# A change to a kernel

A Trainium2 kernel in raw Bass. Each change is traced through the code before it is run; then its result is given, and at the end why.

## The inputs

From the reference program:

~~~python
D_MODEL = 1024
BATCH = 1
SEQ = 1024
DEPTH = 1
MEM_LEN = 256
C_CONV = D_MODEL
CONV_WIDTH = 31
SB_HEADS = 16
SB_HEAD_DIM = D_MODEL // SB_HEADS
D_ATT = SB_HEADS * SB_HEAD_DIM
N_BRANCHES = 2
D_IN = 2 * C_CONV + 3 * D_ATT + N_BRANCHES * D_MODEL
Q_BLOCK = 128
XA_HEADS = 4
XA_HEAD_DIM = D_MODEL // XA_HEADS
PEER_HEADS = 8
PEER_KEYS = 128
PEER_EXPERTS = PEER_KEYS * PEER_KEYS
PEER_QDIM = 256
PEER_HALF = PEER_QDIM // 2
PEER_TOPK = 16
TOK_BLOCK = 128
EPS = 1e-6
kernel_name = "hybrid_conv_stickbreak_peer_block"
_drawn_inputs = setup_inputs
def setup_inputs(seed: int = 0) -> dict:
    key = jax.random.key(seed)
    ks = jax.random.split(key, 26)
    def nrm(k, shape, scale):
        return jax.random.normal(k, shape, jnp.float32) * scale
    def gain(k, shape):
        return 1.0 + 0.01 * jax.random.normal(k, shape, jnp.float32)
    L = DEPTH
    return {
        "x": nrm(ks[0], (BATCH, SEQ, D_MODEL), 1.0),
        "mem": nrm(ks[1], (BATCH, MEM_LEN, D_MODEL), 1.0),
        "norm_mix_g": gain(ks[2], (L, D_MODEL)),
        "w_in": nrm(ks[3], (L, D_MODEL, D_IN), D_MODEL ** -0.5),
        "b_gate": nrm(ks[4], (L, N_BRANCHES * D_MODEL), 0.1),
        "conv_dw_w": nrm(ks[5], (L, CONV_WIDTH, C_CONV), CONV_WIDTH ** -0.5),
        "conv_dw_b": nrm(ks[6], (L, C_CONV), 0.02),
        "conv_ln_g": gain(ks[7], (L, C_CONV)),
        "conv_ln_b": nrm(ks[8], (L, C_CONV), 0.02),
        "w_conv_out": nrm(ks[9], (L, C_CONV, D_MODEL), C_CONV ** -0.5),
        "w_attn_out": nrm(ks[10], (L, D_ATT, D_MODEL), D_ATT ** -0.5),
        "w_out": nrm(ks[11], (L, D_MODEL, D_MODEL), D_MODEL ** -0.5),
        "norm_xattn_g": gain(ks[12], (L, D_MODEL)),
        "norm_mem_g": gain(ks[13], (L, D_MODEL)),
        "w_xq": nrm(ks[14], (L, D_MODEL, D_MODEL), D_MODEL ** -0.5),
        "w_xkv": nrm(ks[15], (L, D_MODEL, 2 * D_MODEL), D_MODEL ** -0.5),
        "w_xo": nrm(ks[16], (L, D_MODEL, D_MODEL), D_MODEL ** -0.5),
        "norm_ffn_g": gain(ks[17], (L, D_MODEL)),
        "w_peer_q": nrm(ks[18], (L, D_MODEL, PEER_HEADS * PEER_QDIM), D_MODEL ** -0.5),
        "peer_sub_keys": nrm(ks[19], (L, 2, PEER_KEYS, PEER_HALF), PEER_HALF ** -0.5),
        "peer_u": nrm(ks[20], (L, PEER_EXPERTS, D_MODEL), D_MODEL ** -0.5),
        "peer_v": nrm(ks[21], (L, PEER_EXPERTS, D_MODEL), PEER_HEADS ** -0.5),
        "norm_final_g": gain(ks[22], (D_MODEL,)),
    }
def setup_inputs(seed=0):
    import zlib
    import numpy as np
    out = dict(_drawn_inputs(seed))
    spreads = {}
    factors = {'norm_mix_g': 4.025,
     'conv_ln_g': 5.307,
     'conv_ln_b': 3.843,
     'norm_xattn_g': 8.0,
     'norm_mem_g': 8.0,
     'norm_ffn_g': 26.352,
     'norm_final_g': 31.792}
    for name, (base, spread) in spreads.items():
        noise = np.random.default_rng([zlib.crc32(name.encode()), seed]).standard_normal(out[name].shape)
        drawn = base * np.exp(spread * noise) if base else spread * noise
        out[name] = __import__('jax').numpy.asarray(drawn.astype(out[name].dtype))
    for name, factor in factors.items():
        out[name] = (out[name] * factor).astype(out[name].dtype)
    return out
~~~

## The kernel

This version passes the check below. Parts that the changes do not touch are left out, as marked.

~~~python
from contextlib import ExitStack
import numpy as np
import concourse.bass as bass
from concourse import mybir
P = 128
D = 1024
T = 1024
M = 256
NC = D // P
NT = T // P
H = 512
TAPS = 31
# ... lines 13 to 18 left out
XH = 4
PH = 8
KEYS = 128
# ... lines 22 to 25 left out
GT = 3
HALF = (384, 256)
TD = sum(HALF)
DENSE = (slice(0, HALF[0]), slice(HALF[0], TD))
ND = NT - GT
# ... lines 31 to 33 left out
SLOTS = 8
F32 = mybir.dt.float32
F32R = mybir.dt.float32r
F16 = mybir.dt.float16
# ... lines 38 to 41 left out
ds = bass.ds
class Phase:
    def __init__(self, nc, tag):
        self.nc, self.tag, self.tensors, self.sems = nc, tag, ExitStack(), []
    def __enter__(self):
        return self
    def sb(self, name, shape, dt=F32):
        return self.tensors.enter_context(self.nc.sbuf_tensor(f"{self.tag}_{name}", shape, dt))
    def at(self, name, shape, dt, offset):
        return self.nc.alloc_sbuf_tensor_at(f"{self.tag}_{name}", shape, dt, offset=offset)
    def ps(self, name, shape):
        return self.tensors.enter_context(self.nc.psum_tensor(f"{self.tag}_{name}", shape, F32))
    def sem(self, name, start=0):
        self.sems.append(self.nc.alloc_semaphore(name=f"{self.tag}_{name}"))
        if start:
            self.nc.gpsimd.sem_inc(self.sems[-1], start)
        return self.sems[-1]
# ... lines 59 to 66 left out
    def __init__(self, m, name, n, room=None):
        self.mean, self.inv, self.rstd = room or [m.sb(f"{name}_{what}", [P, n])[:] for what in ("mean", "inv", "rstd")]
        self.step = m.sem(f"{name}_step")
        self.logged = m.sem(f"{name}_logged")
        self.rooted = m.sem(f"{name}_rooted")
        self.made = m.sem(f"{name}_made")
# ... lines 73 to 93 left out
    def __init__(self, m, sq, total, out):
        self.sq, self.total, self.out = sq, total, out
        self.made, self.added, self.done = m.sem("sq_made"), m.sem("sq_added"), m.sem("sq_summed")
# ... lines 97 to 108 left out
    def sum(self, nc, pe, ones):
        pe.wait_ge(self.added, NC)
        for h in range(2):
            mm = nc.tensor.matmul(self.out[:, h], ones, self.total[:, h * H:h * H + H], start=True, stop=True)
        mm.then_inc(self.done, 1)
def three_pass(nc, out, terms, first=True, last=True):
# ... lines 115 to 120 left out
    def __init__(self, nc, m, buffers, ready=0, loads=0):
        self.nc = nc
        self.raw, self.hi, self.lo = buffers
        self.loaded = [m.sem(f"w_loaded{s}", start=16 * loads) for s in range(2)]
        self.hi_made, self.lo_made = m.sem("whi_made", start=ready), m.sem("wlo_made", start=ready)
# ... lines 126 to 128 left out
    def load(self, sync, stream, n, slot, first=False):
# ... lines 130 to 135 left out
    def split_low(self, pool, n, slot):
        pool.wait_ge(self.hi_made, n + 1)
        self.nc.gpsimd.tensor_tensor(self.lo[:, slot], self.raw[:, slot], self.hi[:, slot].bitcast(F32), ALU.subtract
                                     ).then_inc(self.lo_made, 1)
# ... lines 140 to 142 left out
def mixer_phase(nc, carry, front, wide, weights, y_total, gates, xT, gain, wstream, w_next, conv_w, y_out, attn_out, gate_out, gate_consts):
    with Phase(nc, "mix") as m:
# ... lines 145 to 147 left out
        NG = len(GROUPS)
        NB = NG // 2
# ... lines 150 to 165 left out
        rest = m.sb("rest", [P, P], F32R)
# ... lines 167 to 184 left out
        x_loaded = [m.sem(f"x_loaded{i}") for i in range(4)]
# ... lines 186 to 236 left out
        def halves(place):
            return range(place * 2 * NG // PLACES, (place + 1) * 2 * NG // PLACES) if place < PLACES else ()
# ... lines 239 to 257 left out
        part = room[:, 6:8]
        ATTN_HIGH_AT = {i: i - 1 for i in range(1, NC)}
        ATTN_LOW_AT = {i: i - 2 for i in range(2, NC + 1)}
        NEXT_AT = (1, 9)
# ... lines 262 to 704 left out
    def __init__(self, m, at):
        self.at = at
        self.gate = m.at("gate", [P, 2, T], F32, at)
        self.gb = m.at("gate_b", [P, 2 * NC], F32, at + 9728)
        self.lng, self.lnb = [m.at(name, [P, NC], F32, at + 9792 + 32 * i) for i, name in enumerate(("ln_g", "ln_b"))]
class Memory:
    SIZE = 29 * 1024
    def __init__(self, nc, m):
        self.at = at = (nc.sbuf_base + 31) // 32 * 32
        self.hi, self.lo = [m.at(f"mem_{part}", [P, NC, M], F32R, at + 8192 * i) for i, part in enumerate(("hi", "lo"))]
        self.w_raw = m.at("w_raw2", [P, NC, P], F32, at + 16384)
        self.w_hi, self.w_lo = [m.at(f"w_{part}2", [P, NC, P], F32R, at + 20480 + 4096 * i) for i, part in enumerate(("hi", "lo"))]
        self.ones = m.at("ones", [P, P], F32, at + 28672)
        self.gain, self.mem_gain = [m.at(name, [P, NC], F32, at + 29184 + 32 * i) for i, name in enumerate(("gain", "mem_gain"))]
# ... lines 719 to 730 left out
        part = front[:, 8192:10240].rearrange("p (b t) -> p b t", b=2)
# ... lines 732 to 738 left out
        banks = carry
# ... lines 740 to 748 left out
        g_loaded = [m.sem(f"g_loaded{s}", start=16) for s in range(2)]
        gbn_made, opened = m.sem("gbn_made"), m.sem("opened")
        product = m.sem("product")
# ... lines 752 to 754 left out
        x_loaded, x_stored = m.sem("x_loaded"), m.sem("x_stored")
# ... lines 756 to 979 left out
            def low(k0, k1):
                for k in range(k0, k1):
                    dve.wait_ge(zhi_made, k + 1)
                    nc.vector.tensor_tensor(zlo[:, k], xy[:, k], zhi[:, k].bitcast(F32), ALU.subtract).then_inc(zlo_made, 1)
# ... lines 984 to 1039 left out
def cross_attention_phase(nc, carry, front, wide, weights, memory, pairs, x_in, wstream, x_out, pairs_in, keysT, ffn_gain):
    with Phase(nc, "xattn") as m:
        HC = NC // XH
        MT = M // P
        S = NT // 2
        STEPS = XH * S
# ... lines 1046 to 1053 left out
        SLOTS = [(w.raw[:, 0], w.hi[:, 0], w.lo[:, 0], w.loaded[0]), (w.raw[:, 1], w.hi[:, 1], w.lo[:, 1], w.loaded[1]),
                 (memory.w_raw, memory.w_hi, memory.w_lo, w_loaded2)]
# ... lines 1056 to 1072 left out
        last_stored, made, sum_done = m.sem("last_stored"), m.sem("made"), m.sem("sum_done")
# ... lines 1074 to 1127 left out
        def _(pool):
            nc.gpsimd.memset(pairs.ones[:], 1.0).then_inc(ones_made, 1)
            nc.gpsimd.affine_select(out=ident[:], in_=ones[:], pattern=[[-1, P]], compare_op=ALU.is_equal, fill=0.0,
                                    base=0, channel_multiplier=1).then_inc(made, 1)
# ... lines 1132 to 1147 left out
        def _(pe):
# ... lines 1149 to 1159 left out
            for n in range(KV):
                w.ready(pe, n)
                pe.wait_ge(bank_read, n + 1)
                _, high, low, _ = SLOTS[slot_of(n)]
                for k in range(NC):
                    mm = three_pass(nc, gemm[:, n % 2, 0:M], [(high[:, k], low[:, k], mhi[:, k], mlo[:, k])],
                                    first=(k == 0), last=(k == NC - 1))
# ... lines 1167 to 1170 left out
            def project(n, slot, made=None):
                w.ready(pe, n)
                for h in range(2):
                    pe.wait_ge(bank_read, n * 2 + (h + 1 - KV))
                    hs = slice(h * H, h * H + H)
                    for k in range(NC):
                        if made and h == 0:
                            pe.wait_ge(made[0], made[1](k))
                        mm = three_pass(nc, gemm[:, h], [(w.hi[:, slot, k], w.lo[:, slot, k], hhi[:, k, hs], hlo[:, k, hs])],
                                        first=(k == 0), last=(k == NC - 1))
# ... lines 1181 to 1230 left out
        def _(act):
# ... lines 1232 to 1234 left out
            def values(k):
                act.wait_ge(v_turned, k + 1)
                nc.scalar.activation(v[:, :, k * P:k * P + P], turned[:, k % 2, :, 0:P], ACT.Copy).then_inc(v_made, 1)
# ... lines 1238 to 1378 left out
class PairBuffers:
    SIZE = 43 * 1024
    def __init__(self, m, at):
        KB = 1024
        self.at = at
        self.raw_low, self.raw = [m.at(name, [P, 4, D], dt, at + 48 * KB) for name, dt in (("raw_low", F32R), ("raw", F32))]
        self.hi = m.at("pair_hi", [P, 4, D], F32R, at + 64 * KB)
        self.ones, self.ident = [m.at(name, [P, P], F32, at + 88 * KB + 512 * i) for i, name in enumerate(("pair_ones", "pair_ident"))]
        self.keys = m.at("keys", [P, 2, KEYS], F32, at + 89 * KB)
        self.gain = m.at("ffn_gain", [P, NC], F32, at + 90 * KB)
class Picks:
    def __init__(self, m, at, front_at):
        KB = 1024
        places = [at + x * KB for x in (80, 84, 16, 20, 24, 28, 0, 12)]
        self.slots = [m.at(f"urow{s}", [P, D], F32, place) for s, place in enumerate(places)]
        self.h = m.at("picked_h", [P, GT, D], F32, at + 35 * KB)
        self.x = m.at("picked_x", [P, GT, D], F32, at + 16 * KB)
        self.rows = [m.at(f"rows{t}", [P, PH * TOPK], U32, at + (5632, 7680, 34304)[t]) for t in range(GT)]
        kept_at = front_at + 16 * TD
        self.coef = m.at("coef", [P, GT, PH * TOPK], F32, kept_at)
        self.row = m.at("row", [P, GT, PH * TOPK], U32, kept_at + GT * PH * TOPK * 4)
        self.small_at = at + 101888
class TileProducts:
    def __init__(self, m, nc, pairs, h_hi, h_lo, out, pairs_in):
        self.nc, self.out, self.pairs_in = nc, out, pairs_in
        self.h_hi, self.h_lo = h_hi, h_lo
        m.sb("tiles", [P, 12 * 1024])
        assert (nc.sbuf_base + 31) // 32 * 32 == pairs.at + 48 * 1024
        m.sb("pairs", [P, pairs.SIZE // 4])
        self.raw_low, self.raw, self.hi = pairs.raw_low, pairs.raw, pairs.hi
        self.ps = m.ps("products", [P, 4, H])
        self.loaded = [m.sem(f"tile_loaded{s}", start=16) for s in range(4)]
        self.hi_made, self.lo_made = m.sem("tile_hi_made", start=4), m.sem("tile_lo_made", start=4)
        self.done = m.sem("product_done")
# ... lines 1413 to 1424 left out
    def low(self, dve, x, s):
        dve.wait_ge(self.hi_made, x + 1)
        self.nc.vector.tensor_tensor(self.raw_low[:, s], self.raw[:, s], self.hi[:, s].bitcast(F32), ALU.subtract
                                     ).then_inc(self.lo_made, 1)
# ... lines 1429 to 1439 left out
    def product(self, pe, x, s, h, width):
        if h == 0:
            pe.wait_ge(self.lo_made, x + 1)
        pe.wait_ge(self.read, x * 2 + (h - 3))
        bank = 2 * (s % 2) + h
        mm = three_pass(self.nc, self.ps[:, bank, 0:width], [self.term(s, h, k, width) for k in range(NC)])
        mm.then_inc(self.done, 1)
# ... lines 1447 to 1461 left out
def select_phase(nc, h_hi, h_lo, front, pairs, tiles, picks, tail_stored, x_out, pairs_in, a_out, x2t, u_stream, u_rows):
    with Phase(nc, "select") as m:
        K = TOPK
        KINDS = pair_kinds()
        N = len(KINDS)
# ... lines 1467 to 1502 left out
        made = m.sem("made")
# ... lines 1504 to 1541 left out
        def _(sync):
            sync.dma_start(x_out[:, NC - 1], xT[:, NC - 1]).then_inc(x_stored, 16)
            u = 0
            for n, kind in enumerate(KINDS):
                for c in range(2):
# ... lines 1547 to 1552 left out
                    if n == N - 2 and c == 0:
                        sync.dma_start(tiles.raw[0][:], u_stream[0]).then_inc(ahead_loaded, 16)
                    if kind is None:
                        sync.wait_ge(pr.read, 2 * x + 2)
                        sync.dma_start(a_out[u], pr.dense(c)).then_inc(pr.freed[c] if n < N - 1 else tail_stored, 16)
                        u += 1
            for c in range(2):
                sync.wait_ge(pr.freed[c], 16 * (N - 1) + 1)
            sync.wait_ge(ahead_loaded, 16)
        @block.gpsimd
        def _(pool):
# ... lines 1564 to 1569 stand in the diff
                if k == 0:
# ... lines 1571 to 1713 left out
        def _(dve):
            tt, ts = nc.vector.tensor_tensor, nc.vector.tensor_single_scalar
# ... lines 1716 to 1720 left out
            for h in range(2):
                dve.wait_ge(norms[h].made, 1)
            def h_low(k):
                dve.wait_ge(hhi_made, k + 1)
# ... lines 1725 to 1731 stand in the diff
                    dve.wait_ge(x_stored, 16)
                nc.vector.scalar_tensor_tensor(out=xT[:, k], in0=xT[:, k], scalar=g_sb[:, k:k + 1], in1=rstd,
                                               op0=ALU.mult, op1=ALU.mult).then_inc(h_made, 1)
# ... lines 1735 to 1739 left out
            def gates(hd):
# ... lines 1741 to 1821 left out
            def rows(hd):
# ... lines 1823 to 1839 left out
            def body(hd, first, last):
# ... lines 1841 to 1843 left out
                def low(place):
                    ahead = tile_of(hd, 0)[0] + 1 + 2 * PAIRS[hd] * (place + 1) // 12
                    for x in range(low_at[0], ahead):
                        pr.low(dve, x, x % 4)
                    low_at[0] = max(low_at[0], ahead)
# ... lines 1849 to 1933 left out
            for t in range(GT):
                tt(picks.coef[:, t], dots_of[:, t], res[:, 2, ND + t].rearrange("p h k -> p (h k)"), ALU.mult).then_inc(coef_made, 1)
                nc.vector.tensor_copy(picks.row[:, t], picks.rows[t][:]).then_inc(coef_made, 1)
class FirstTiles:
    ROOM = 35 * 1024
    def __init__(self, m, at):
        self.at = at
        places = [at + 8192, at + 12288, at]
# ... lines 1942 to 1954 stand in the diff
        self.done = m.sem("a_done")
        self.gelu = m.sem("a_gelu")
        self.stored = [[m.sem(f"a_stored{h}{s}") for s in range(5)] for h in range(2)]
    def load(self, sync, n):
        if n >= 3:
            sync.wait_ge(self.done, 2 * (n - 3) + 2)
        sync.dma_start(self.raw[n % 3][:], self.u_stream[n]).then_inc(self.loaded[n % 3], 16)
    def store(self, sync, tile0, n, h):
        sync.wait_ge(self.gelu, 2 * n + h + 1)
        sync.dma_start(self.a_out[tile0 + n, :, DENSE[h]], self.out[h][n % 5][:]).then_inc(self.stored[h][n % 5], 16)
    def all_stored(self, eng, tiles):
        for h in range(2):
            for s in range(5):
                eng.wait_ge(self.stored[h][s], 16 * len(range(s, tiles, 5)))
# ... lines 1969 to 1973 left out
    def split_low(self, pool, n):
        pool.wait_ge(self.hi_made, n + 1)
        self.nc.gpsimd.tensor_tensor(self.lo[n % 3][:], self.raw[n % 3][:], self.hi[n % 2][:].bitcast(F32), ALU.subtract
                                     ).then_inc(self.lo_made, 1)
    def product(self, pe, n, h):
        pe.wait_ge(self.lo_made, n + 1)
        if n:
            pe.wait_ge(self.gelu, 2 * n + h - 1)
        mm = three_pass(self.nc, self.ps[:, h, 0:HALF[h]], [(self.hi[n % 2][:, k], self.lo[n % 3][:, k],
                                                             self.h_hi[:, k // 4 * 2 + h, k % 4, 0:HALF[h]],
                                                             self.h_lo[:, k // 4 * 2 + h, k % 4, 0:HALF[h]]) for k in range(NC)])
        mm.then_inc(self.done, 1)
    def activate(self, act, n, h):
        act.wait_ge(self.done, 2 * n + h + 1)
        if n >= 5:
            act.wait_ge(self.stored[h][n % 5], 16 * (n // 5))
        self.nc.scalar.activation(self.out[h][n % 5][:], self.ps[:, h, 0:HALF[h]], ACT.Gelu_apprx_tanh).then_inc(self.gelu, 1)
def spread_value_phase(nc, h_hi, h_lo, tiles, picks, tail_stored, h_hi_at, front, front_at, u_stream, a_out, g_out, x_in, v_stream, final_gain, out,
                       v_rows, x2t, gain_rows, picked_out):
    with Phase(nc, "spread") as m:
        B = 16
# ... lines 1995 to 2007 stand in the diff
        m.sb("first", [P, tiles.ROOM // 4])
        gate2_at = tiles.at + 24 * 1024
# ... lines 2010 to 2019 stand in the diff
        NQ = 4
        QC = NC // NQ
        QG = 2 * QC
        SG = NQ * QG
        AG = SG // 2
        KB = 1024
# ... lines 2026 to 2034 stand in the diff
        g_sb = m.at("gain", [P, NC], F32, tiles.at + 34 * 1024 + 256)
        ones = m.at("ones", [P, P], F32, tiles.at + 34 * 1024 + 288)
        VALUE = (384, 256)
        token_half = [slice(0, VALUE[0]), slice(VALUE[0], TD)]
        def product_of(k, h):
            q, turn = k // QC, k % QC
            if turn == 0:
                return banks[:, q, 0:VALUE[0]] if h == 0 else banks[:, 4 + q // 2, q % 2 * 256:q % 2 * 256 + VALUE[1]]
            return banks[:, 6 + h, 0:VALUE[h]]
# ... lines 2044 to 2067 stand in the diff
        square_of = [room(act_room, h, 0, 2).rearrange("p (b t) -> p b t", b=2) for h in range(2)]
        total_of = [room(act_room, h, 2) for h in range(2)]
        x_rest = m.sem("x_rest")
        squared = [m.sem(f"squared{h}") for h in range(2)]
        summed = [m.sem(f"summed{h}") for h in range(2)]
# ... lines 2073 to 2091 stand in the diff
            with eng.Fori(0, NG // 2 - 1) as gg:
                for par in range(2):
# ... lines 2094 to 2108 left out
        y_norm = Rsqrt(m, "y_norm", GT, [m.at(f"y_{what}", [P, GT], F32, picks.small_at + 32 * (i + 1))[:]
                                         for i, what in enumerate(("mean", "inv", "rstd"))])
# ... lines 2111 to 2113 left out
        def _(sync):
            def load_tile(e, i, j):
# ... lines 2116 to 2184 stand in the diff
                    sync.dma_start(out[:, k, token_half[h]], acc[:, k, token_half[h]]).then_inc(out_stored, 16)
            for t in range(GT):
# ... lines 2187 to 2189 left out
            sync.wait_ge(y_stored, 16 * GT)
        def split_low(eng, low, raw, high):
# ... lines 2192 to 2199 stand in the diff
            pool.wait_ge(g_done, N * NB)
            def fetch(g, par, s):
# ... lines 2202 to 2206 left out
                nc.gpsimd.indirect_dma_start(v_slots[s][:], None, v_rows, bass.IndirectOffsetOnAxis(row_of[:, par, t, j:j + 1], 0)
                                             ).then_inc(row_loaded[s], 16)
# ... lines 2209 to 2224 stand in the diff
                return parts[:, row, n * B:n * B + B].unsqueeze(2).to_broadcast([P, B, KEYS // 2, 2])
            def one_hot(dst, row, n):
                keys = iota[:].rearrange("p (k a) -> p k a", a=2).unsqueeze(1).to_broadcast([P, B, KEYS // 2, 2])
                return nc.vector.tensor_tensor(pairwise(dst), keys, twice(row, n), ALU.is_equal)
            for n in range(N):
                b = n % 3
                if n >= 3:
                    dve.wait_ge(g_done, (n - 2) * NB)
# ... lines 2233 to 2235 left out
                high, low = pairwise(gate[b][:, 0]), pairwise(gate[b][:, 1])
                one_hot(gate[b][:, 1], 1, n).then_inc(eq_made, 1)
                dve.wait_ge(eq_made, n + 1)
# ... lines 2239 to 2249 stand in the diff
            def add(g, w):
                k, h = w // QG * QC + w % 2, w // 2 % 2
                dve.wait_ge(o_done, g * SG + (2 * SG + w + 1))
                before = x_first if isinstance(g, int) and g == 0 and k == 1 else acc[:, k]
                nc.vector.tensor_tensor(acc[:, k, token_half[h]], before[:, token_half[h]], product_of(k, h), ALU.add
                                        ).then_inc(added, 1)
            def weigh_pick(g, par, s):
                t, j = s % GT, s // GT
                if s == 0:
                    dve.wait_ge(listed, g * 2 + 2)
                dve.wait_ge(row_loaded[s], g * 16 + 16)
# ... lines 2261 to 2274 stand in the diff
                        dve.wait_ge(x_loaded[w // QG], 32)
                    if w % 2:
                        add(g, w)
                    opening = isinstance(g, int) and g == 0
                    if opening and w == 4:
                        dve.wait_ge(y_loaded, 16)
                    places = FIRST_PICKED if opening else PICKED
                    for s in range(places[w], places[w + 1]):
                        weigh_pick(g, par, s)
                    e, turn = divmod(w - 3 if opening else w, 3)
                    if following and turn == 0 and 0 <= e < E:
# ... lines 2286 to 2292 stand in the diff
            def add_last(h, i):
                k = LAST_ADDED[h][i]
                shared = k + 2 if h == 1 and k % 4 == 0 else k
                dve.wait_ge(o_done, (NG - 1) * SG + (2 * SG + NC * h + max(LAST_MADE[h].index(k), LAST_MADE[h].index(shared)) + 1))
                nc.vector.tensor_tensor(acc[:, k, token_half[h]], acc[:, k, token_half[h]], product_of(k, h), ALU.add
# ... lines 2298 to 2303 left out
            def finish(h, k):
                nc.vector.scalar_tensor_tensor(out=acc[:, k, token_half[h]], in0=acc[:, k, token_half[h]], scalar=g_sb[:, k:k + 1],
                                               in1=norms[h].rstd, op0=ALU.mult, op1=ALU.mult).then_inc(y_made, 1)
# ... lines 2307 to 2309 left out
            body(0, 0)
            with dve.Fori(0, NG // 2 - 1) as gg:
                for par in range(2):
                    body(gg * 2 + (par + 1), 1 - par)
            dve.wait_ge(c_loaded, 32)
            dve.wait_ge(x_rest, 32)
            for k in range(NC):
                add_last(0, k)
                if k == 1:
                    low(NG - 1, 3)
                for s in range(k * SV // NC, (k + 1) * SV // NC):
# ... lines 2321 to 2355 left out
        def _(pe):
            def step(n):
                b = n % 3
                pe.wait_ge(gated, 2 * n + 2)
                pe.wait_ge(one1_made, n + 1)
                for bank in range(NB):
                    if n:
                        pe.wait_ge(staged, (n - 1) * NB + bank + 1)
                    for x in range(4):
                        t = 4 * bank + x
# ... lines 2366 to 2373 stand in the diff
                opening = isinstance(g, int) and g == 0
                for w in range(SG):
                    q, d, h = w // QG, w % 2, w // 2 % 2
                    if w % QG == 0:
                        pe.wait_ge(vhi_made, g * NQ + (q + 1))
                        pe.wait_ge(vlo_made, g * NQ + (q + 1))
# ... lines 2380 to 2382 left out
                    for e in range(E):
                        if w == 0:
                            pe.wait_ge(ahi_made, g * E + (e + 1))
                            pe.wait_ge(alo_made, g * E + (e + 1))
                        mm = three_pass(nc, product_of(q * QC + d, h),
                                        [(vhi[:, q, e, dp], vlo[q][:, e, dp], ahi[par][:, e, hs], alo[par][:, e, hs])],
                                        first=(e == 0 and (d == 1 or (opening and (h == 0 or q % 2 == 0)))), last=(d == 1 and e == E - 1))
# ... lines 2390 to 2393 left out
            def last(g, par):
                for w in range(SG):
# ... lines 2396 to 2403 left out
                    for e in range(E):
                        if w == 0:
                            pe.wait_ge(ahi_made, g * E + (e + 1))
                            pe.wait_ge(alo_made, g * E + (e + 1))
                        mm = three_pass(nc, product_of(k, h), [(vhi[:, q, e, dp], vlo[q][:, e, dp], ahi[par][:, e, token_half[h]],
                                                                alo[par][:, e, token_half[h]])],
                                        first=(d == 1 and e == 0), last=(e == E - 1 and (d == 1 or h == 0 or q % 2 == 1)))
# ... lines 2411 to 2414 left out
            groups(pe, body, last)
            sum_squares(1)
# ... lines 2417 to 2463 stand in the diff
                nc.scalar.activation(coef_of[:, par], picks.coef[:, :, ds(g * E, E)], ACT.Copy).then_inc(listed, 1)
            list_picks(0, 0)
            def body(g, par):
                list_picks(g, par)
                for e in range(E):
# ... lines 2469 to 2474 left out
            act_eng.wait_ge(alo_made, NG * E)
# ... lines 2476 to 2484 left out
            for t in range(GT):
                act_eng.wait_ge(picked, SV + 1 + NG * SV + t)
# ... lines 2487 to 2493 left out
            norms[1].root(nc, act_eng)
def build(nc, a, out, picked_out):
    def scratch(name, shape):
        return nc.dram_tensor(name, shape, F32).ap()
# ... lines 2498 to 2504 stand in the diff
        with Phase(nc, "shared") as m:
            wide = m.sb("wide_hi", [P, NC, T], F32R), m.sb("wide_lo", [P, NC, T], F32R)
# ... lines 2507 to 2518 left out
        h_hi_at = (nc.sbuf_base + 31) // 32 * 32
        h_hi, h_lo = [tensors.enter_context(nc.sbuf_tensor(name, [P, 4, 4, H], F32R)) for name in ("h_hi", "h_lo")]
        join = tensors.enter_context(Phase(nc, "join"))
        tail_stored = join.sem("tail_stored")
        tiles = FirstTiles(join, (nc.sbuf_base + 31) // 32 * 32)
# ... lines 2524 to 2527 left out
def kernel(x, mem, norm_mix_g, w_in, b_gate, conv_dw_w, conv_dw_b, conv_ln_g, conv_ln_b,
# ... lines 2529 to 2577 left out
    rows = [dense[DENSE[0]], picked[0], dense[DENSE[1]], picked[1], picked[2]]
    return np.ascontiguousarray(np.concatenate(rows, 0))[None]
~~~

## The check

Each version is built for the chip and then run in the instruction-level simulator with its race detector on. The run must end, and the outputs must be finite and agree with the reference within bounds. A version can fail by a data race, a semaphore race, a deadlock, NaN or inf, wrong values, a read of memory that it has not written, or a refusal by the build. The simulator fills memory that was never written with NaN and refuses most reads of bytes that still belong to an earlier tile. The race detector takes semaphore waits and drains, with what follows from them, as order. Queue order serves between TensorE's matmuls and transposes, except in the row-tile case below; on another engine it does not order a compute instruction's write after an earlier compute instruction's read, whatever the distance. It also counts as data races, when nothing orders them, two engines on one PSUM bank and 32-partition quadrant, reads included; two matmuls from different row tiles of one tiling mode into one bank and quadrant; and two Pool instructions in which different Q7 cores both read or both write the same 16 partitions, the cores being counted from each operand's start partition. A wait on an engine's compute instruction covers its earlier compute instructions. Most reads of SBUF or PSUM bytes last written under another tensor's name are refused, padding included.

## Change 1, to the kernel above

~~~diff
--- before.py
+++ after.py
@@ -1564,6 +1564,8 @@
             nc.gpsimd.iota(iota16[:], pattern=[[1, K]], base=0, channel_multiplier=0,
                            allow_small_or_imprecise_dtypes=True).then_inc(made, 1)
             nc.gpsimd.iota(fifteen[:].rearrange("p t k -> p (t k)"), pattern=[[0, NT * K]], base=K - 1, channel_multiplier=0).then_inc(made, 1)
+            nc.gpsimd.iota(tiles.iota[:], pattern=[[1, KEYS]], base=0, channel_multiplier=0,
+                           allow_small_or_imprecise_dtypes=True).then_inc(made, 1)
             pool.wait_ge(x2t_stored, 16)
             def fetch(hd, k):
                 t, j, s = k % GT, k // GT, k % SLOTS
@@ -1725,7 +1727,7 @@
                 b = k // 4 * 2
                 tt(h_lo[:, b:b + 2, k % 4], xT[:, k].rearrange("p (n t) -> p n t", n=2), h_hi[:, b:b + 2, k % 4].bitcast(F32),
                    ALU.subtract).then_inc(hlo_made, 1)
-            dve.wait_ge(made, 2)
+            dve.wait_ge(made, 3)
             dve.wait_ge(x_turned, GT)
             for k in range(NC):
                 if k == NC - 1:
@@ -1942,13 +1944,14 @@
         self.lo = [m.at(f"ulo{i}", [P, NC, P], F32R, place) for i, place in enumerate(places)]
         self.raw = [m.at(f"uraw{i}", [P, NC, P], F32, place) for i, place in enumerate(places)]
         self.hi = [m.at(f"uhi{i}", [P, NC, P], F32R, at + 16384 + 4096 * i) for i in range(2)]
+        self.iota = m.at("iota", [P, KEYS], F16, at + 34 * 1024)
 class Experts1:
-    def __init__(self, nc, m, tiles, h_hi, h_lo, u_stream, a_out, ps, spare_at, h_hi_at):
+    def __init__(self, nc, m, tiles, h_hi, h_lo, u_stream, a_out, ps, spare_at, half_at):
         self.nc, self.h_hi, self.h_lo, self.u_stream, self.a_out = nc, h_hi, h_lo, u_stream, a_out
         self.lo, self.raw, self.hi = tiles.lo, tiles.raw, tiles.hi
         self.out = ([m.at(f"ugelu{i}", [P, HALF[0]], F32, at)
                      for i, at in enumerate([tiles.at + x for x in (4096, 6144, 32768)] + [spare_at, spare_at + 4 * HALF[0]])],
-                    [m.at(f"uhalf{i}", [P, HALF[1]], F32, h_hi_at + x) for i, x in enumerate((25600, 27648, 29696, 31744, 58368))])
+                    [m.at(f"uhalf{i}", [P, HALF[1]], F32, half_at + 4 * HALF[1] * i) for i in range(5)])
         self.ps = ps
         self.loaded = [m.sem(f"u_loaded{s}", start=16 if s < 1 else 0) for s in range(3)]
         self.hi_made, self.lo_made = m.sem("uhi_made", start=1), m.sem("ulo_made", start=1)
@@ -1995,13 +1998,13 @@
         NB = B // 4
         STEPS = P // B
         N = ND * STEPS
-        PER = (5, 5, 5, 5, 8)
-        FIRST, BETWEEN = 5, (5, 5, 5, 5, 3)
         TILES = KEYS - SELECT_TILES
-        NS = 4
-        REST = 2 * PER[ND - 1] - FIRST - BETWEEN[ND - 1]
+        HALVES = 2 * TILES
+        FIRST, REST = 3, 7
+        QUARTERS = N // 2
+        W = 2 * B
+        SLOTS = 2
         parts = front[:, 0:4 * TD].bitcast(F16).rearrange("p (r t a) -> p r t a", r=4, a=2)
-        assert sum(PER) == TILES
         one1 = front[:, 4096:7168].bitcast(F16).rearrange("p (b t n) -> p b t n", b=3, t=B)
         gate0 = front[:, 7168:11264].bitcast(F16).rearrange("p (b i t n) -> p b i t n", b=2, i=2, t=B)
         assert (nc.sbuf_base + 31) // 32 * 32 == tiles.at
@@ -2010,10 +2013,11 @@
         gate2 = m.at("gate2", [P, 2, B, KEYS], F16, gate2_at)
         gate = (gate0[:, 0], gate0[:, 1], gate2[:])
         stage_at = (nc.sbuf_base + 31) // 32 * 32
-        stage = m.sb("stage", [P, KEYS, P])
+        m.sb("stage", [P, 4 * KEYS * W])
+        stage = [m.at(f"stage{s}", [P, KEYS, W], F32, stage_at + (32 + 16 * s) * 1024) for s in range(SLOTS)]
         banks = m.ps("banks", [P, 8, H])
-        ex = Experts1(nc, m, tiles, h_hi, h_lo, u_stream, a_out, banks[:, 0:2], front_at + 13 * 1024, h_hi_at)
-        iota = m.at("iota", [P, KEYS], F16, tiles.at + 34 * 1024)
+        ex = Experts1(nc, m, tiles, h_hi, h_lo, u_stream, a_out, banks[:, 0:2], front_at + 13 * 1024, stage_at + 10 * 1024)
+        iota = tiles.iota
         ps = banks[:, 2:2 + NB].rearrange("p b (x k) -> p b x k", k=KEYS)
         E = 4
         NG = KEYS // E
@@ -2026,9 +2030,10 @@
         acc = m.at("acc", [P, NC, TD], F32, h_hi_at)
         act = m.at("act", [P, E, TD], F32, front_at)
         vraw = m.at("vraw", [P, NQ, E, QC * P], F32, front_at + 16 * KB)
+        v_first = [m.at(f"vfirst{q}", [P, E, 2 * QC * P], F32, h_hi_at + (8 + 16 * q) * KB)[:, :, QC * P:] for q in range(NQ)]
         vlo = [m.at(f"vlo{q}", [P, E, QC * P], F32R, front_at + (32 + 4 * q) * KB if q < 3 else gate2_at) for q in range(NQ)]
         x_first = m.at("x_first", [P, TD], F32, gate2_at + 4 * KB)
-        graw = m.at("graw", [P, E, TD], F32, stage_at)
+        graw = m.at("graw", [P, QUARTERS, E, W], F32, stage_at)
         vhi = m.at("vhi", [P, NQ, E, QC * P], F32R, stage_at + 16 * KB)
         ahi = [m.at(f"ahi{par}", [P, E, TD], F32R, at) for par, at in enumerate((stage_at + 32 * KB, h_hi_at + 32 * KB))]
         alo = [m.at(f"alo{par}", [P, E, TD], F32R, at) for par, at in enumerate((stage_at + 32 * KB + 16 * TD, h_hi_at + 32 * KB + 16 * TD))]
@@ -2044,24 +2049,24 @@
         sums = [banks[:, h, 0:VALUE[h]] for h in range(2)]
         LAST_MADE = (tuple(range(NC)), (0, 2, 1, 4, 3, 6, 5, 7))
         LAST_ADDED = (tuple(range(NC)), (0, 2, 1, 3, 4, 6, 5, 7))
-        iota_made = m.sem("iota_made")
         eq_made = m.sem("eq_made")
         one1_made = m.sem("one1_made")
         gated = m.sem("gated")
         g_done = m.sem("g_done")
         staged = m.sem("staged")
-        stored = m.sem("stored")
+        stored = [m.sem(f"stored{s}") for s in range(SLOTS)]
         c_loaded, ones_made = m.sem("c_loaded"), m.sem("ones_made")
         x_loaded = [m.sem(f"x_loaded{q}") for q in range(NQ)]
         a_loaded = [m.sem(f"a_loaded{e}") for e in range(E)]
-        g_loaded = [m.sem(f"g_loaded{e}") for e in range(E)]
+        g_loaded = m.sem("g_loaded")
+        first_loaded = [m.sem(f"first_loaded{q}") for q in range(NQ)]
         v_loaded = [m.sem(f"v_loaded{q}") for q in range(NQ)]
         vhi_made, vlo_made = m.sem("vhi_made"), m.sem("vlo_made")
         weighted = m.sem("weighted")
         ahi_made, alo_made = m.sem("ahi_made"), m.sem("alo_made")
         o_done = m.sem("o_done", start=2 * SG)
         added = m.sem("added", start=2)
-        act_room, gate_room = act[:].rearrange("p e t -> p (e t)"), graw[:].rearrange("p e t -> p (e t)")
+        act_room, gate_room = act[:].rearrange("p e t -> p (e t)"), graw[:].rearrange("p n e t -> p (n e t)")
         def room(row, h, at, n=1):
             return row[:, TD * at + n * VALUE[0] * h:TD * at + n * VALUE[0] * h + n * VALUE[h]]
         norms = [Rsqrt(m, f"norm{h}", VALUE[h], (room(gate_room, h, 0), room(act_room, h, 3), room(gate_room, h, 1))) for h in range(2)]
@@ -2073,19 +2078,20 @@
         sum_done = [m.sem(f"sum_done{h}") for h in range(2)]
         sum_read = [m.sem(f"sum_read{h}") for h in range(2)]
         y_made, out_stored = m.sem("y_made"), m.sem("out_stored")
-        def halves(tt):
-            every = [(sum(PER[:tt]) + i // 2, i % 2) for i in range(2 * PER[tt])]
-            return every[:FIRST], every[FIRST:FIRST + BETWEEN[tt]], every[FIRST + BETWEEN[tt]:]
-        def order(tt, half, step):
-            first, between, rest = halves(tt)
-            for n, h in first:
-                half(n, h)
-            for st in range(STEPS):
-                step(tt * STEPS + st)
-                for n, h in between[BETWEEN[tt] * st // STEPS:BETWEEN[tt] * (st + 1) // STEPS]:
-                    half(n, h)
-            for n, h in rest:
-                half(n, h)
+        def halves_after(n):
+            return FIRST + (HALVES - FIRST - REST) * (n + 1) // N
+        def order(half, step):
+            for i in range(FIRST):
+                half(i // 2, i % 2)
+            for n in range(N):
+                step(n)
+                for i in range(halves_after(n - 1), halves_after(n)):
+                    half(i // 2, i % 2)
+            for i in range(HALVES - REST, HALVES):
+                half(i // 2, i % 2)
+        def all_gates_stored(eng):
+            for s in range(SLOTS):
+                eng.wait_ge(stored[s], 16 * (QUARTERS // SLOTS))
         def groups(eng, body, last, first=True):
             if first:
                 body(0, 0)
@@ -2116,69 +2122,68 @@
                 if j is not None:
                     sync.wait_ge(alo_made, j)
                 sync.dma_start(act[:, e], a_out[i].rearrange("a p t -> (a p) t")).then_inc(a_loaded[e], 16)
-            def load_gates(e, i):
-                sync.dma_start(graw[:, e].rearrange("p (n t) -> p n t", t=P),
-                               g_out.rearrange("n p a t -> a p n t")[i].rearrange("a p n t -> (a p) n t")).then_inc(g_loaded[e], 16)
+            def load_gates(i):
+                sync.dma_start(graw[:].rearrange("p n e t -> p n (e t)"),
+                               g_out[:, :, i, :].rearrange("n p j t -> p n (j t)")).then_inc(g_loaded, 16)
             def load_values(q, i, j):
                 if j is not None:
                     sync.wait_ge(vlo_made, j)
                 sync.dma_start(vraw[:, q], v_stream[i, q].rearrange("a p e n -> (a p) e n")).then_inc(v_loaded[q], 16)
-            def beside(half):
-                if half == -1:
+            def beside(i):
+                if i == FIRST + 4:
+                    for q in range(NQ):
+                        sync.dma_start(v_first[q], v_stream[0, q]).then_inc(first_loaded[q], 16)
+                if i == HALVES - REST - 1:
                     sync.wait_ge(gated, 2 * N)
                     sync.wait_ge(one1_made, N)
+                    for e in range(E):
+                        load_tile(e, ds(e, 1), None)
                     sync.wait_ge(g_done, N * NB)
                     for h in range(2):
                         sync.dma_start(x_first[:, DENSE[h]], x_in[:, 1, H * h:H * h + HALF[h]]).then_inc(x_loaded[0], 16)
-                    load_tile(0, ds(0, 1), None)
-                    load_values(0, ds(0, 1), None)
-                if half == 3:
-                    load_tile(1, ds(1, 1), None)
-                if half == 4:
-                    sync.wait_ge(stored, 16 * NS * ND)
-                    load_gates(0, ds(0, 1))
-                    load_gates(1, ds(1, 1))
-                    for e in range(2, E):
-                        load_tile(e, ds(e, 1), None)
-                        load_gates(e, ds(e, 1))
-                    for q in range(1, NQ):
-                        load_values(q, ds(0, 1), None)
+                if i == HALVES - REST + 1:
+                    all_gates_stored(sync)
+                    load_gates(ds(0, E))
+                    for q in range(NQ):
+                        load_values(q, ds(1, 1), None)
             ex.load(sync, 1)
             ex.load(sync, 2)
             for n in range(TILES):
                 ex.store(sync, SELECT_TILES, n, 0)
-                beside(2 * n - (2 * TILES - REST))
+                beside(2 * n)
                 if n + 3 < TILES:
                     ex.load(sync, n + 3)
                 ex.store(sync, SELECT_TILES, n, 1)
-                beside(2 * n + 1 - (2 * TILES - REST))
+                beside(2 * n + 1)
             sync.wait_ge(ex.done, 2 * TILES)
-            def load_sums(q):
+            sync.wait_ge(vlo_made, NQ)
+            def load_sum(k, done):
                 for h in range(2):
-                    part = slice(q * QC, q * QC + QC)
-                    sync.dma_start(acc[:, part, DENSE[h]], x_in[:, part, H * h:H * h + HALF[h]]).then_inc(x_loaded[q], 16)
-            load_sums(1)
-            load_tile(0, ds(E, 1), 1)
-            load_gates(0, ds(E, 1))
+                    sync.dma_start(acc[:, k, DENSE[h]], x_in[:, k, H * h:H * h + HALF[h]]).then_inc(done, 16)
+            load_sum(3, x_loaded[1])
             sync.dma_start(y[:], x2t).then_inc(y_loaded, 16)
-            for e in range(1, E):
-                if e + 1 < NQ:
-                    load_sums(e + 1)
+            for e in range(E):
+                if e in (1, 2):
+                    load_sum(2 * e + 3, x_loaded[e + 1])
                 load_tile(e, ds(E + e, 1), e + 1)
-                load_gates(e, ds(E + e, 1))
-            for q in range(NQ):
-                load_values(q, ds(1, 1), q + 1)
-            for h in range(2):
-                sync.dma_start(acc[:, 0, DENSE[h]], x_in[:, 0, H * h:H * h + HALF[h]]).then_inc(x_rest, 16)
+            sync.wait_ge(weighted, E)
+            load_gates(ds(E, E))
             ex.all_stored(sync, TILES)
             sync.dma_start(g_sb[:], final_gain).then_inc(c_loaded, 16)
             sync.dma_start(gain_b[:], gain_rows).then_inc(c_loaded, 16)
             with sync.Fori(1, NG - 1) as g:
-                for e in range(E):
-                    load_tile(e, ds(g * E + (E + e), 1), g * E + (e + 1))
-                    load_gates(e, ds(g * E + (E + e), 1))
-                for q in range(NQ):
+                load_tile(0, ds(g * E + E, 1), g * E + 1)
+                load_tile(1, ds(g * E + (E + 1), 1), g * E + 2)
+                load_values(0, ds(g + 1, 1), g * NQ + 1)
+                load_tile(2, ds(g * E + (E + 2), 1), g * E + 3)
+                sync.wait_ge(weighted, g * E + E)
+                load_gates(ds(g * E + E, E))
+                load_values(1, ds(g + 1, 1), g * NQ + 2)
+                load_tile(3, ds(g * E + (E + 3), 1), g * E + 4)
+                for q in range(2, NQ):
                     load_values(q, ds(g + 1, 1), g * NQ + (q + 1))
+            for k in range(0, NC, QC):
+                load_sum(k, x_rest)
             for h in range(2):
                 for k in range(NC):
                     sync.wait_ge(y_made, NC * h + k + 1)
@@ -2192,8 +2197,6 @@
             return eng.tensor_tensor(low, raw, high.bitcast(F32), ALU.subtract)
         @block.gpsimd
         def _(pool):
-            nc.gpsimd.iota(iota[:], pattern=[[1, KEYS]], base=0, channel_multiplier=0,
-                           allow_small_or_imprecise_dtypes=True).then_inc(iota_made, 1)
             for n in range(1, TILES):
                 ex.split_low(pool, n)
             nc.gpsimd.memset(ones[:], 1.0).then_inc(ones_made, 1)
@@ -2209,16 +2212,15 @@
             def body(g, par):
                 opening = isinstance(g, int) and g == 0
                 if opening:
-                    pool.wait_ge(stored, 16 * NS * ND)
+                    all_gates_stored(pool)
                     pool.wait_ge(ex.done, 2 * TILES)
-                    pool.wait_ge(vhi_made, 3)
+                    pool.wait_ge(vlo_made, NQ)
                     ex.all_stored(pool, TILES)
                 for s in range(SV):
                     fetch(g, par, s)
             groups(pool, body, body)
         @block.vector
         def _(dve):
-            dve.wait_ge(iota_made, 1)
             def pairwise(ap):
                 return ap.rearrange("p t (k a) -> p t k a", a=2)
             def twice(row, n):
@@ -2239,11 +2241,12 @@
                 nc.vector.tensor_tensor(high, low, twice(2, n), ALU.mult).then_inc(gated, 1)
                 dve.wait_ge(gated, 2 * n + 1)
                 nc.vector.tensor_tensor(low, low, twice(3, n), ALU.mult).then_inc(gated, 1)
-            dve.wait_ge(stored, 16 * NS * ND)
             def weigh(g, par, e):
                 dve.wait_ge(a_loaded[e], g * 16 + 16)
-                dve.wait_ge(g_loaded[e], g * 16 + 16)
-                nc.vector.tensor_tensor(act[:, e], act[:, e], graw[:, e], ALU.mult).then_inc(weighted, 1)
+                if e == 0:
+                    dve.wait_ge(g_loaded, g * 16 + 16)
+                rows = act[:, e].rearrange("p (n t) -> p n t", t=W)
+                nc.vector.tensor_tensor(rows, rows, graw[:, :, e], ALU.mult).then_inc(weighted, 1)
             def split(g, par, e):
                 dve.wait_ge(ahi_made, g * E + (e + 1))
                 split_low(nc.vector, alo[par][:, e], act[:, e], ahi[par][:, e]).then_inc(alo_made, 1)
@@ -2261,14 +2264,15 @@
                 dve.wait_ge(picked, g * SV + (s + SV + 1))
                 nc.vector.scalar_tensor_tensor(out=y[:, t], in0=v_slots[s][:], scalar=coef_of[:, par, t, j:j + 1],
                                                in1=y[:, t], op0=ALU.mult, op1=ALU.add).then_inc(picked, 1)
-            def low(g, q):
+            def low(g, q, raw=None):
                 dve.wait_ge(vhi_made, g * NQ + (q + 1))
-                split_low(nc.vector, vlo[q][:], vraw[:, q], vhi[:, q]).then_inc(vlo_made, 1)
+                split_low(nc.vector, vlo[q][:], vraw[:, q] if raw is None else raw, vhi[:, q]).then_inc(vlo_made, 1)
+            dve.wait_ge(g_done, N * NB)
+            for q in range(NQ):
+                low(0, q, v_first[q])
             for e in range(E):
                 weigh(0, 0, e)
                 split(0, 0, e)
-            for q in range(3):
-                low(0, q)
             def body(g, par, following=True):
                 for w in range(SG):
                     if isinstance(g, int) and g == 0 and w % QG == 1:
@@ -2286,7 +2290,7 @@
                         weigh(g + 1, 1 - par, e)
                     if following and turn == 2 and 0 <= e < E:
                         split(g + 1, 1 - par, e)
-                    if w == 4:
+                    if w == 4 and not opening:
                         low(g, 3)
                     if following and w in LOWS:
                         low(g + 1, LOWS.index(w))
@@ -2366,8 +2370,7 @@
                         for i in range(2):
                             mm = nc.tensor.matmul(ps[:, bank, x], one1[:, b, t], gate[b][:, i, t], start=(i == 0), stop=(i == 1))
                     mm.then_inc(g_done, 1)
-            for tt in range(ND):
-                order(tt, lambda n, h: ex.product(pe, n, h), step)
+            order(lambda n, h: ex.product(pe, n, h), step)
             pe.wait_ge(staged, N * NB)
             pe.wait_ge(ex.gelu, 2 * TILES)
             def body(g, par):
@@ -2417,47 +2420,40 @@
         @block.scalar
         def _(act_eng):
             def values(g, q):
-                act_eng.wait_ge(v_loaded[q], g * 16 + 16)
+                act_eng.wait_ge(v_loaded[q], g * 16)
                 act_eng.wait_ge(o_done, g * SG + (SG + (q + 1) * QG))
                 nc.scalar.activation(vhi[:, q], vraw[:, q], ACT.Copy).then_inc(vhi_made, 1)
+            def first_values(q):
+                act_eng.wait_ge(first_loaded[q], 16)
+                nc.scalar.activation(vhi[:, q], v_first[q], ACT.Copy).then_inc(vhi_made, 1)
             def weighted_high(g, par, e):
                 act_eng.wait_ge(weighted, g * E + (e + 1))
                 act_eng.wait_ge(o_done, g * SG + SG)
                 nc.scalar.activation(ahi[par][:, e], act[:, e], ACT.Copy).then_inc(ahi_made, 1)
-            def beside(half):
-                if half == 5:
-                    act_eng.wait_ge(stored, 16 * NS * ND)
-                    values(0, 0)
-                    for e in range(2):
-                        weighted_high(0, 0, e)
-                if half == 6:
-                    for e in range(2, E):
-                        weighted_high(0, 0, e)
-                    values(0, 1)
-                if half == 7:
-                    values(0, 2)
-                    values(0, 3)
+            def beside(i):
+                if HALVES // 2 <= i < HALVES // 2 + 2 * NQ and i % 2 == 0:
+                    first_values((i - HALVES // 2) // 2)
+                if i >= HALVES - E:
+                    weighted_high(0, 0, i - (HALVES - E))
             def half(n, h):
                 ex.activate(act_eng, n, h)
                 if h == 1 and n + 2 < TILES:
                     ex.split_high(act_eng, n + 2)
-                beside(2 * n + h - (2 * TILES - REST))
+                beside(2 * n + h)
             def step(n):
-                tt, st = n // STEPS, n % STEPS
-                if st == 0 and tt:
-                    act_eng.wait_ge(stored, 16 * NS * tt)
+                quarter, slot = n // 2, n // 2 % SLOTS
+                if n % 2 == 0 and quarter >= SLOTS:
+                    act_eng.wait_ge(stored[slot], 16 * (quarter // SLOTS))
                 for bank in range(NB):
                     act_eng.wait_ge(g_done, n * NB + bank + 1)
-                    nc.scalar.activation(stage[:, :, st * B + 4 * bank:st * B + 4 * bank + 4], ps[:, bank].rearrange("p t i -> p i t"),
+                    at = n % 2 * B + 4 * bank
+                    nc.scalar.activation(stage[slot][:, :, at:at + 4], ps[:, bank].rearrange("p t i -> p i t"),
                                          ACT.Copy, scale=1.0 / GATE_SCALE).then_inc(staged, 1)
-                if st == STEPS - 1:
+                if n % 2:
                     act_eng.wait_ge(staged, (n + 1) * NB)
-                    for i in range(NS):
-                        part = slice(i * KEYS // NS, (i + 1) * KEYS // NS)
-                        nc.scalar.dma_start(g_out[tt, :, part, :], stage[:, part, :]).then_inc(stored, 16)
+                    nc.scalar.dma_start(g_out[quarter, :, 0:KEYS], stage[slot][:]).then_inc(stored[slot], 16)
             ex.split_high(act_eng, 1)
-            for tt in range(ND):
-                order(tt, half, step)
+            order(half, step)
             def list_picks(g, par):
                 act_eng.wait_ge(picked, g * SV + GT)
                 nc.scalar.activation(row_of[:, par], picks.row[:, :, ds(g * E, E)], ACT.Copy).then_inc(listed, 1)
@@ -2498,7 +2494,7 @@
     full = [P, NC, T]
     conv, attn, half, logits = scratch("conv", full), scratch("attn", full), scratch("half", full), scratch("logits", [P, 2, NC, T])
     x1, x2, x2t = scratch("x1", full), scratch("x2", full), scratch("x2t", [P, GT, D])
-    gelu_u, gates = scratch("gelu_u", [KEYS, P, TD]), scratch("gates", [ND, P, KEYS + 8, P])
+    gelu_u, gates = scratch("gelu_u", [KEYS, P, TD]), scratch("gates", [4 * ND, P, KEYS + 8, P // 4])
     with ExitStack() as tensors:
         front_at = (nc.sbuf_base + 31) // 32 * 32
         front = tensors.enter_context(nc.sbuf_tensor("front", [P, 11264], F32))
~~~

### Trace

1. Hunks in order.
- Select, Pool: adds an `iota` into `tiles.iota` with one more `made`; DVE's wait goes 2 → 3.
- `FirstTiles`/`Experts1`: `iota` at +34 KiB; `uhalf` moves from `h_hi_at` to `half_at`.
- Spread constants: `HALVES`, `FIRST, REST = 3, 7`, `QUARTERS`, `W`, `SLOTS`.
- `stage` becomes two slots; new `v_first`; `graw` becomes `[P, QUARTERS, E, W]`.
- `iota_made` goes; `stored` is a list, `g_loaded` single, `first_loaded` new.
- `order` is interleaved over all 56 halves.
- Sync: gate, value, tile and sum loads are rearranged; `x_rest` now serves a loop over k.
- Pool, DVE, PE, ACT follow; the `gates` scratch becomes `[20, P, 136, 32]`.

2. Constants. TD = 640, ND = 5, B = 16, so STEPS = 8, N = 40, NB = 4. The removed `assert sum(PER) == TILES` gives TILES = 28, HALVES = 56. QUARTERS = 20, W = 32. `halves_after(-1)` = 3, `halves_after(19)` = 26, `halves_after(39)` = 49 = 56 − 7. Every half is therefore visited once, and PE and ACT share the one order.

3. Does the moved iota have a writer before its reader? Pool writes 256 bytes at +34816. `picks.rows[2]` ends at 34304 + 512 = 34816, and `picks.h` starts at 35840. DVE itself performs `dve.wait_ge(made, 3)` in the earlier phase, so its later `one_hot` reads are ordered, under the same tensor. Other select buffers are in left-out lines. Values up to 127 are exact in F16. On the printed lines this closes.

4. Stage space. `4 * KEYS * W` floats is 64 KiB, as before. From `stage_at`: `graw` 20·4·32·4 = 10240 bytes, 0–10 KiB; `uhalf` five times 1 KiB, 10–15; `vhi` 16–32; slots 32–48 and 48–64. `ahi[0]`/`alo[0]` occupy 32–52 KiB, over the slots. ACT writes `ahi[0]` only after `weighted`; DVE's `weigh` waits for `g_loaded`, and Sync loads that after `all_gates_stored(sync)`. Each slot takes 10 stores, and the wait is 160 on each. That ordering holds.

5. Is slot reuse safe? Step n = 4 gives quarter 2, slot 0, waiting `stored[0]` ≥ 16; n = 38 gives quarter 19, slot 1, waiting 144, that is nine earlier stores. Only one store per slot is in flight. Before the DMA ACT waits `staged` ≥ (n + 1)·4. Nothing is ambiguous in these counts.

6. Does the gate layout agree? Step n writes tokens n % 2 · 16 within quarter n // 2, so global token 16n. The load takes `[20, P, 4, 32]`, with (j t) contiguous in 128 elements, into `graw` as 20 × 128. `weigh` views `act[:, e]` as 20 × 32 against `graw[:, :, e]`. Shapes match. The last load is `ds(124, 4)`, within 136.

7. Does `v_first` overwrite operands still in use? Its rows start at (8 + 16q) KiB and use the upper 1 KiB of each 2 KiB row. Those are columns 256–511 of blocks 1 and 3 of `h_hi` and `h_lo`. `ex.product` with h = 1 reads only `0:HALF[1]`, that is 0–255. No byte is shared. The load comes at i = 7; ACT's copies at i = 28, 30, 32, 34 wait for `first_loaded[q]`.

8. Low parts: DVE waits `g_done` ≥ 160 before writing `vlo` over `gate0` and gate2, then waits `vhi_made`. Four calls advance `vlo_made` to 4; the opening body's `low(g, 3)` is skipped by `not opening`. `values(1, q)` waits `v_loaded[q]` ≥ 16, the first such load. These counts agree.

9. Can Sync block the halves? At i = 48 it has seen gelu 49, so step 39 precedes in PE order and the `g_done` wait is reachable. At i = 50 it needs the stores ACT issued up to step 39. `weighted_high(0, 0, 0)` at i = 52 needs `g_loaded`, issued at i = 50. No cycle appears.

10. Sums into `acc`, which spans h_hi_at + 0–20 KiB over `v_first[0]`. `sync.wait_ge(ex.done, 2 * TILES)` and `sync.wait_ge(vlo_made, NQ)` precede `load_sum(3, x_loaded[1])`; then e = 1 gives k = 5 and e = 2 gives k = 7. Each `x_loaded` gets two increments of 16, matching DVE's 32. `add` uses k = w // 4 · 2 + w % 2 with odd w: 1, 3, 5, 7, and k = 1 takes `x_first`. The odd columns close.

11. And the even columns? Formerly `load_sums(q)` brought k = 2, 4, 6 under `x_loaded`, with only k = 0 on `x_rest`: two DMAs, total 32. Now `for k in range(0, NC, QC): load_sum(k, x_rest)` runs k = 0, 2, 4, 6, two DMAs each, so eight DMAs and a total of 128. DVE's line stands unchanged before its last adds: `dve.wait_ge(x_rest, 32)`.

12. Does another line cover k = 2, 4, 6? After the wait comes `add_last(0, k)` for k = 0, 1, 2, ... Its printed body waits only on `o_done` and then reads `acc[:, k, token_half[h]]`. The loop's printed lines before k = 2 are `low(NG - 1, 3)` and pick work, which depend on ACT and row loads, not on these DMAs. Sync issues the eight with no wait between. So 32 of 128 can be reached by any mix of partial completions: the Trainium skill's DMA page says completion is not FIFO per issuing engine, and that two DMAs in flight on one semaphore can fill each other's counts. Even k = 0 is not guaranteed by 32, and k = 2, 4, 6 are not ordered at all.

13. Other remaining places: Pool's `vlo_made` ≥ 4 covers both readers of `v_first`, since each DVE low follows ACT's copy. `load_gates` in the loop follows `weighted` ≥ g·4 + 4, the last reader of the old `graw`. Both hold.

14. Weighing. The fault of steps 11 and 12 exists on every schedule as a missing order, even where the loads happen to finish early and the values come out right. It has two faces: the wait for 32 can be met by different ones of the eight unordered DMAs, and the later reads of `acc` are unordered with their writes. The ambiguous wait comes first in DVE's order, before any `add_last`. A semaphore race is the forecast, with a data race on `acc` as the near alternative.

Verdict before the run: it fails with a semaphore race (chance of passing: 4 in 100).

### Result

The version failed with a semaphore race.

~~~text
SemaphoreRace: DVE (I-25289) waits for semaphore $159 spread_x_rest >= 32, which can be met by SP (I-24164) (incremented it to 16), SP (I-24165) (incremented it to 32) and also by SP (I-24170) (incremented it to 112), SP (I-24171) (incremented it to 128): on hardware the wait may pass after either.
~~~

## Trying a fix

Steps 11 and 12 found this. SP's I-24164 and I-24165 are the first pair of `load_sum(k, x_rest)`, I-24170 and I-24171 the last; DVE's I-25289 is `dve.wait_ge(x_rest, 32)`. The repair makes it count all four pairs, 4 · 2 · 16 = 128, before any `add_last`.

~~~diff
--- before.py
+++ after.py
@@ -2317,5 +2317,5 @@
                     body(gg * 2 + (par + 1), 1 - par)
             dve.wait_ge(c_loaded, 32)
-            dve.wait_ge(x_rest, 32)
+            dve.wait_ge(x_rest, 32 * (NC // QC))
             for k in range(NC):
                 add_last(0, k)
~~~

`NC // QC` is 4, so the wait is for 128, the sum of all eight increments of 16; no subset can meet it, and every even column of `acc` lands before DVE's last adds. Sync issues these loads without waiting for those adds, so no cycle arises. The printed tile, gate and value counts close. The remaining risk is a data race in left-out lines that the first message hid, such as another tensor over the even columns. Chance of passing: 88 in 100.

The patched version passed the check.

The run confirms the count: with the wait at 128 the semaphore race is gone, and no data race on `acc` remains. It was not run on a chip. The patch cures the fault, since DVE now waits for all eight loads, and it keeps every hunk of the change. It gives up a possible overlap: `add_last(0, 0)` also waits for k = 2, 4 and 6, where one semaphore per column would hold it only for its own pair. No hunk was tested alone.

## Why change 1 failed

Where several DMAs in flight raise one semaphore, the count of a wait on it shows that a given one has landed only if that count cannot be reached without that DMA's full increment. The rule rests on the Trainium skill's DMA page: completion is not FIFO per issuing engine. Before the change the two loads of k = 0 were the semaphore's full count.

A chip would be exposed too: by that page, `add_last` could read `acc` for k = 0, 2, 4 or 6 before its load has landed, or have its sum overwritten by the late load. The chip was not run.

The trace in hindsight. The forecast was right. Step 11 decided it with its count; step 12 excluded another guard, and step 14 put the ambiguous wait before the unordered `acc` reads. Step 12 speaks of the loop's printed lines, and part of that loop is left out; step 3 says that other select buffers are in left-out lines. The patched version shares every other line of the change, so its pass settles the checker's view of the doubts about the iota, stage slots, `v_first`, `graw` and the `vlo_made` counts. The data race on `acc` named as the near alternative goes with the same wait; the patched version does not have it.

To carry over. When a change puts more DMAs on an existing semaphore, total the increments again and compare every wait on it, unchanged ones included: with all of them in flight, only the full total shows that any given one has landed.
